# A change to a kernel

A Trainium2 kernel in Tile. Each change is traced through the code before it is run; then its result is given, and at the end why.

## The inputs

From the reference program:

~~~python
D_MODEL = 2048
BATCH = 1
SEQ = 256
DEPTH = 1
DEC_BATCH = 8
DEC_SEQ = 4
PAST_LEN = 2048
PAGE_SIZE = 128
CONV_DIM = D_MODEL // 2
CONV_GROUPS = 8
CONV_WIDTH = 3
SG_DIM = D_MODEL // 2
SG_GROUPS = 8
SG_HEAD = SG_DIM // SG_GROUPS
CHUNK = 128
D_FF = -(-8 * D_MODEL // (3 * 256)) * 256
N_MOD = 6
EPS = 1e-6
IN_SPLITS = (CONV_DIM, CONV_DIM, CONV_DIM, SG_DIM, SG_DIM, D_MODEL, D_MODEL)
IN_COLS = sum(IN_SPLITS)
kernel_name = "hybrid_shortconv_gmlp_decoder_step"
_drawn_inputs = setup_inputs
def setup_inputs(seed: int = 0) -> dict:
    key = jax.random.key(seed)
    ks = jax.random.split(key, 24)
    nrm = lambda k, shape, scale: jax.random.normal(k, shape, jnp.float32) * scale
    L = DEPTH
    return {
        "x_prompt": nrm(ks[0], (BATCH, SEQ, D_MODEL), 1.0),
        "x_sample": nrm(ks[1], (DEC_BATCH, DEC_SEQ, D_MODEL), 1.0),
        "state_conv": nrm(ks[2], (L, DEC_BATCH, CONV_WIDTH - 1, CONV_DIM), 1.0),
        "c_prompt": nrm(ks[3], (BATCH, D_MODEL), 1.0),
        "c_sample": nrm(ks[4], (DEC_BATCH, D_MODEL), 1.0),
        "g_mix": 1.0 + nrm(ks[5], (L, D_MODEL), 0.02),
        "g_ffn": 1.0 + nrm(ks[6], (L, D_MODEL), 0.02),
        "w_ada": nrm(ks[7], (L, D_MODEL, N_MOD * D_MODEL), 0.5 * D_MODEL ** -0.5),
        "b_ada": nrm(ks[8], (L, N_MOD * D_MODEL), 0.02),
        "w_in": nrm(ks[9], (L, D_MODEL, IN_COLS), D_MODEL ** -0.5),
        "w_conv": nrm(ks[10], (L, CONV_WIDTH, CONV_DIM), CONV_WIDTH ** -0.5),
        "g_v": 1.0 + nrm(ks[11], (L, SG_DIM), 0.02),
        "w_sg": nrm(ks[12], (L, SG_GROUPS, CHUNK, CHUNK), CHUNK ** -0.5),
        "b_sg": 1.0 + nrm(ks[13], (L, SG_GROUPS, CHUNK), 0.02),
        "w_pa": nrm(ks[14], (L, CONV_DIM, D_MODEL), CONV_DIM ** -0.5),
        "w_pb": nrm(ks[15], (L, SG_DIM, D_MODEL), SG_DIM ** -0.5),
        "w_out": nrm(ks[16], (L, D_MODEL, D_MODEL), D_MODEL ** -0.5),
        "w_ffn_in": nrm(ks[17], (L, D_MODEL, 2 * D_FF), D_MODEL ** -0.5),
        "w_ffn_out": nrm(ks[18], (L, D_FF, D_MODEL), D_FF ** -0.5),
        "g_final": 1.0 + nrm(ks[19], (D_MODEL,), 0.02),
    }
def setup_inputs(seed=0):
    import zlib
    import numpy as np
    out = dict(_drawn_inputs(seed))
    spreads = {}
    factors = {'g_ffn': 8.0, 'g_v': 7.889, 'b_sg': 24.519, 'g_final': 8.369}
    for name, (base, spread) in spreads.items():
        noise = np.random.default_rng([zlib.crc32(name.encode()), seed]).standard_normal(out[name].shape)
        drawn = base * np.exp(spread * noise) if base else spread * noise
        out[name] = __import__('jax').numpy.asarray(drawn.astype(out[name].dtype))
    for name, factor in factors.items():
        out[name] = (out[name] * factor).astype(out[name].dtype)
    return out
~~~

## The kernel

This version passes the check below.

~~~python
import numpy as np
import concourse.bass as bass
from concourse import mybir
F32 = mybir.dt.float32
F32R = mybir.dt.float32r
BF16 = mybir.dt.bfloat16
ALU = mybir.AluOpType
AF = mybir.ActivationFunctionType
P = 128
D = 2048
T = 288
TP = 256
TU = T + 10
NB = 8
NS = 4
NC = 9
DFF = 5632
SLOTS = 92
RAW = 7
SEG = 4
SPB = 4
GK = 0.7978845608028654
GC = 0.044715
EPS = 1e-6
C_BADA, C_GMIX, C_SEL, C_SELK, C_ID, C1_END = np.cumsum([0, 96, 16, 36, 18, 128]).tolist()
C_GFFN, C_GFIN, C_WCONV, C_STATE, C_MASK, C_MASKS, C2_END = np.cumsum([0, 16, 16, 24, 128, 128, 32]).tolist()
ADA_UNITS = [
    ("aA", (16, 16, 0, 0), 2, 4),
    ("aC", (18, 18, 2, 2), 3, 2),
    ("aD", (21, 21, 5, 5), 3, 2),
    ("aE", (24, 28, 8, 12), 4, 1),
    ("a2", (32, 36, 40, 44), 4, 1),
    ("a3", (48, 52, 56, 60), 4, 1),
    ("a4", (64, 68, 72, 76), 4, 1),
    ("a5", (80, 84, 88, 92), 4, 1),
]
TB = (0, 128, 160)
ROOTLESS = 32
LATER = 48
XCUT = (0, 2, 6, 10, 14, 16)
STREAMS = {
    "wA": (0, 2, 8),
    "wB": (2, 3, 4),
    "wX": (5, 3, 4),
    "wC": (2, 6, 2),
    "wD": (8, 8, 2),
    "pa": (0, 8, 2),
    "pb": (0, 8, 2),
    "wo": (0, 16, 1),
    "fk": (0, 4, 4),
    "fi": (0, 16, 1),
    "f0": (0, 11, 1),
    "f1": (11, 11, 1),
    "f2": (22, 11, 1),
    "f3": (33, 11, 1),
}
def decoder_kernel(tc, d):
    nc = tc.nc
    from contextlib import ExitStack
    with ExitStack() as es:
        def pool(name, bufs=1, **kw):
            return es.enter_context(tc.tile_pool(name=name, bufs=bufs, **kw))
        pc = pool("const")
        pw = pool("wstream")
        pslot = pool("slots", SLOTS)
        ptmp = pool("tmp", 5)
        pps = pool("psum", 4, space=bass.MemoryType.PSUM)
        with tc.manual_schedule(engines={nc.tensor.engine}):
            _body(tc, nc, d, pc, pw, pslot, ptmp, pps)
def _body(tc, nc, d, pc, pw, pslot, ptmp, pps):
    ids = [0]
    def nm(s):
        ids[0] += 1
        return f"{s}_{ids[0]}"
    def const(name, shape, dt=F32):
        return pc.tile(shape, dt, tag=name, name=name)
    def slot(dt=F32, shape=(P, T)):
        return pslot.tile(list(shape), dt, tag="s", name=nm("s"), padded_shape=[P, TU])
    def tmp(n=T):
        return ptmp.tile([P, n], F32, tag="t", name=nm("t"), padded_shape=[P, TU])
    def psmain():
        return pps.tile([P, 512], F32, tag="main", name=nm("pm"), bufs=4)
    def psmisc():
        return pps.tile([P, 512], F32, tag="misc", name=nm("px"), bufs=3)
    V, A, G, PE, SY = nc.vector, nc.scalar, nc.gpsimd, nc.tensor, nc.sync
    ct = const("ct", [P, 16, NC])
    A.dma_start(ct, d["c"])
    cp1 = const("cp1", [P, C1_END])
    A.dma_start(cp1, d["cpack1"])
    cp = const("cp", [P, C2_END])
    bada = cp1[:, C_BADA : C_BADA + 96]
    gmix = cp1[:, C_GMIX : C_GMIX + 16]
    gffn = cp[:, C_GFFN : C_GFFN + 16]
    gfin = cp[:, C_GFIN : C_GFIN + 16]
    wconv = cp[:, C_WCONV : C_WCONV + 24].rearrange("p (m k) -> p m k", k=3)
    state = cp[:, C_STATE : C_STATE + 128].rearrange("p (m b k) -> p m b k", m=8, k=2)
    ident = cp1[:, C_ID : C_ID + 128]
    mask = cp[:, C_MASK : C_MASK + 128]
    masks = cp[:, C_MASKS : C_MASKS + 32]
    sel = cp1[:, C_SEL : C_SEL + 36]
    selk = cp1[:, C_SELK : C_SELK + 18]
    x = const("x", [P, 16, T])
    def load_x(i):
        a, b = XCUT[i : i + 2]
        SY.dma_start(x[:, a:b, :], d["x"][:, a:b, :])
    ones = const("ones", [P, P])
    V.memset(ones, 1.0)
    mhalf = const("mhalf", [P, 16])
    V.memset(mhalf, -0.5)
    cs = const("cs", [P, 16, 32])
    V.memset(cs, 0.0)
    ctt = const("ctt", [P, 16, NC])
    A.activation(ctt, ct, AF.Tanh, scale=0.5)
    V.scalar_tensor_tensor(ctt, ctt, 1.0, ct, ALU.add, ALU.mult)
    V.tensor_scalar(cs[:, :, :NC], ctt, 0.5, None, ALU.mult)
    mod = const("mod", [P, 96, NC])
    gm1 = const("gm1", [P, 16, NC])
    gm2 = const("gm2", [P, 16, NC])
    zout = const("zout", [P, 8, 18])
    class SquareSum:
        def __init__(self):
            self.acc, self.last = None, None
        def add(self, a):
            q = tmp() if self.last is not None else ptmp.tile([P, T], F32, tag="acc", name=nm("acc"), bufs=1)
            A.activation(q, a, AF.Square)
            if self.last is not None:
                if self.acc is None:
                    self.acc = self.last
                else:
                    V.tensor_tensor(self.acc, self.acc, self.last, ALU.add)
            self.last = q
    def token_rstd(ss, n, half=False, gaps=None):
        got = {}
        steps = [lambda: sums(got, ss, 0), lambda: sums(got, ss, 3), lambda: roots(got, n, half)]
        for f, gap in zip(steps, gaps or (0, 0, 0)):
            if gaps:
                later(f, gap)
            else:
                f()
        return got
    def sums(got, ss, c):
        if c == 0:
            got["ps"] = psmisc()
        square_sum(got["ps"], ss.last if c else ss.acc, c, True, True)
    def square_sum(ps, a, c, first, last):
        for tb, o in enumerate(TB):
            PE.matmul(
                ps[:, c + tb : c + tb + 1],
                a[:, o : o + 128],
                ones[:, 0:1],
                start=first,
                stop=last,
                skip_group_check=True,
            )
    def roots(got, n, half, both=True):
        ps = got["ps"]
        r = got["r"] = ptmp.tile([P, 3], F32, tag="r", name=nm("r"), bufs=2)
        e = ptmp.tile([P, 3], F32, tag="e", name=nm("e"), bufs=2)
        V.tensor_scalar(e, ps[:, 0:3], 1.0 / n, EPS, ALU.mult, ALU.add)
        if both:
            V.scalar_tensor_tensor(e, ps[:, 3:6], 1.0 / n, e, ALU.mult, ALU.add)
        G.tensor_tensor(r, e, mhalf[:, 0:3], ALU.pow)
        if half:
            V.tensor_scalar(r, r, 0.5, None, ALU.mult)
    def rstd_bcast(got):
        r = got["r"]
        ps = psmisc()
        for tb in range(3):
            a = 0 if tb < 2 else 96
            PE.matmul(
                ps[:, TB[tb] + a : TB[tb] + 128],
                r[a:, tb : tb + 1].to_broadcast([P - a, P]),
                ident[a:, a:],
                start=True,
                stop=True,
            )
        return ps[:, :T]
    def triple(out, w, a, first, last):
        (wh, wl), (ah, al) = w, a
        PE.matmul(out, wh, ah, start=first, stop=False)
        PE.matmul(out, wh, al, start=False, stop=False)
        lh = PE.matmul(out, wl, ah, start=False, stop=last)
        since[0] += 1
        return lh
    pending, since = [], [0]
    def later(f, gap=0):
        if not pending:
            since[0] = 0
        pending.append((f, gap))
    def drain(force=False):
        while pending and (force or since[0] >= pending[0][1]):
            since[0] = 0
            pending.pop(0)[0]()
    def sam(ap):
        return ap.rearrange("p (b s) -> p b s", s=NS)
    def bc4(ap):
        return ap.unsqueeze(2).to_broadcast([P, NB, NS])
    def split(a, n=T):
        hi = slot(F32R, (P, n))
        A.copy(hi, a)
        lo = slot(F32R, (P, n))
        V.tensor_tensor(lo, a, hi.bitcast(F32), ALU.subtract)
        return hi, lo
    def normed(kt, rb):
        t = slot()
        V.tensor_tensor(t, x[:, kt, :], rb, ALU.mult)
        return t
    def modulate(ks, get, gm, sh0, out):
        hs, his = {}, {}
        def affine(k, t):
            h = tmp()
            hi = slot(F32R)
            A.activation(
                h[:, :TP], t[:, :TP], AF.Identity, bias=mod[:, sh0 + k, 0:1], scale=gm[:, k, 0:1]
            )
            V.tensor_tensor(sam(h[:, TP:]), sam(t[:, TP:]), bc4(gm[:, k, 1:]), ALU.mult)
            V.tensor_tensor(sam(h[:, TP:]), sam(h[:, TP:]), bc4(mod[:, sh0 + k, 1:]), ALU.add)
            A.copy(hi, h)
            hs[k], his[k] = h, hi
        def finish_(k):
            lo = slot(F32R)
            V.tensor_tensor(lo, hs[k], his[k].bitcast(F32), ALU.subtract)
            out[k] = (his[k], lo)
        ts = {}
        n = len(ks)
        for i in range(n + 2):
            if i < n:
                ts[i] = get(ks[i])
            if 1 <= i <= n:
                affine(ks[i - 1], ts.pop(i - 1))
            if i >= 2:
                finish_(ks[i - 2])
    def residual(m, ps, gt0):
        t = tmp()
        V.tensor_tensor(sam(t[:, TP:]), sam(ps[:, TP:T]), bc4(mod[:, gt0 + m, 1:]), ALU.mult)
        V.scalar_tensor_tensor(x[:, m, :TP], ps[:, :TP], mod[:, gt0 + m, 0:1], x[:, m, :TP], ALU.mult, ALU.add)
        V.tensor_tensor(x[:, m, TP:], t[:, TP:], x[:, m, TP:], ALU.add)
    def gelu2(a):
        q = tmp()
        A.activation(q, a, AF.Square)
        V.tensor_scalar(q, q, GC, 1.0, ALU.mult, ALU.add)
        V.tensor_tensor(q, q, a, ALU.mult)
        A.activation(q, q, AF.Tanh, scale=GK)
        V.scalar_tensor_tensor(a, q, 1.0, a, ALU.add, ALU.mult)
    class Step:
        defer = False
        raw = None
        parts = None
    class Ada(Step):
        cur = {}
        def __init__(self, unit, blk):
            self.name, self.fb, self.nq, self.nk = unit
            self.blk = blk
        def load(self):
            self.ks = 2 if self.fb[0] == self.fb[1] else 1
            n = self.nk * 512 * self.nq // self.ks
            self.raw = pw.tile([P, n], F32, tag="raw", name=nm("raw"), bufs=RAW, padded_shape=[P, 2048])
            w = 1024 if self.name == "aA" else n
            for o in range(0, n, w):
                SY.dma_start(self.raw[:, o : o + w], d[self.name][self.blk][:, o : o + w])
        def split(self):
            pass
        half = None
        def run(self):
            w, ks = self.nq * 128, self.ks
            if self.blk == 0:
                Ada.cur[self.name] = pps.tile([P, 512], F32, tag="ada", name=nm("ada"), bufs=1)
            acc = Ada.cur[self.name]
            for k in range(self.nk // ks):
                if self.half and 2 * k * ks == self.nk:
                    self.half()
                for j in range(4):
                    kt = self.blk * self.nk + k * ks + j % ks
                    o = (k * 4 + j) * w
                    PE.matmul(
                        acc[32 * j : 32 * j + 32, :w],
                        cs[:, kt, :],
                        self.raw[:, o : o + w],
                        start=(kt < ks),
                        stop=(kt >= 16 - ks),
                        tile_position=(0, 32 * j),
                        skip_group_check=True,
                    )
            if (self.blk + 1) * self.nk == 16 and not self.defer:
                self.tail()
        def tail(self, gap=3):
            w, ks, acc = self.nq * 128, self.ks, Ada.cur[self.name]
            ev = ptmp.tile([P, 512], F32, tag="ev", name=nm("ev"), bufs=1)
            A.copy(ev[:, :w], acc[:, :w])
            def rest():
                ps = psmisc()
                sl, ng = (sel, 4) if ks == 1 else (selk, 2)
                c = ng * NC
                for q in range(self.nq):
                    PE.matmul(ps[:, c * q : c * q + c], ev[:, 128 * q : 128 * q + 128], sl, start=True, stop=True)
                pv = ps[:, : c * self.nq].rearrange("p (q j i) -> p q j i", j=ng, i=NC)
                for j in range(ng):
                    f, nq = self.fb[j * ks], self.nq
                    V.tensor_tensor(
                        mod[:, f : f + nq, :],
                        pv[:, :, j, :],
                        bada[:, f : f + nq].unsqueeze(2).to_broadcast([P, nq, NC]),
                        ALU.add,
                    )
            if gap:
                later(rest, gap)
            else:
                rest()
    class Blk(Step):
        def __init__(self, name, idx, rhs, sink):
            self.name, self.idx, self.rhs, self.sink = name, idx, rhs, sink
            self.k0, self.nk, self.nm = STREAMS[name]
        def load(self):
            n = self.nk * self.nm * 128
            self.raw = pw.tile([P, n], F32, tag="raw", name=nm("raw"), bufs=RAW, padded_shape=[P, 2048])
            for a in range(0, n, self.cut or n):
                e = min(n, a + (self.cut or n))
                SY.dma_start(self.raw[:, a:e], d[self.name][self.idx][:, a:e])
        cut, width, outer = None, T, False
        def split(self, most=99):
            n = self.nk * self.nm
            nseg = -(-n // SEG)
            per = -(-n // nseg)
            self.parts = self.parts or []
            for s in range(len(self.parts), n, per):
                if most == 0:
                    return
                most -= 1
                e = min(n, s + per)
                w = (e - s) * 128
                hi = pw.tile([P, w], F32R, tag="hi", name=nm("hi"), bufs=SPB, padded_shape=[P, SEG * 128])
                A.copy(hi, self.raw[:, s * 128 : e * 128])
                lo = pw.tile([P, w], F32R, tag="lo", name=nm("lo"), bufs=SPB, padded_shape=[P, SEG * 128])
                V.tensor_tensor(lo, self.raw[:, s * 128 : e * 128], hi.bitcast(F32), ALU.subtract)
                for i in range(e - s):
                    self.parts.append((hi[:, i * 128 : i * 128 + 128], lo[:, i * 128 : i * 128 + 128]))
        def run(self):
            if self.outer:
                return self.run_outer()
            for j in range(self.nm):
                ps = psmain()
                for k in range(self.nk):
                    triple(
                        ps[:, : self.width], self.parts[j * self.nk + k], self.rhs(self.k0 + k), k == 0, k == self.nk - 1
                    )
                    if k < self.nk - 1:
                        drain()
                self.sink(self.idx * self.nm + j, ps)
                drain()
        def run_outer(self):
            pss = [psmain() for _ in range(self.nm)]
            h = self.nk // 2
            for k0 in (0, h):
                for j, ps in enumerate(pss):
                    for k in range(k0, k0 + h):
                        triple(ps[:, :T], self.parts[j * self.nk + k], self.rhs(self.k0 + k), k == 0, k == self.nk - 1)
            for j, ps in enumerate(pss):
                self.sink(self.idx * self.nm + j, ps)
            drain()
    class KBlk(Blk):
        def run(self):
            if self.idx == 0:
                S["kps"] = [psmain() if j else psmisc() for j in range(self.nm)]
            nb = 16 // self.nk
            for k in range(self.nk):
                ah, al = self.rhs(self.idx * self.nk + k)
                first, last = self.idx + k == 0, self.idx == nb - 1 and k == self.nk - 1
                for j in range(self.nm):
                    ps = S["kps"][j]
                    self.last = triple(ps[:, :TU], self.parts[k * self.nm + j], (ah, al), first, last)
                    if not last:
                        drain()
            if self.idx == nb - 1:
                drain(True)
                for j, ps in enumerate(S.pop("kps")):
                    self.sink(j, ps)
    class Do(Step):
        def __init__(self, f, gap=0):
            self.f, self.gap = f, gap
        def load(self):
            pass
        split = load
        def run(self):
            self.f()
    units = {u[0]: u for u in ADA_UNITS}
    def ada(name):
        u = units[name]
        return [Ada(u, b) for b in range(16 // u[3])]
    S = {}
    wb = const("wb", [P, 288], BF16)
    G.memset(wb, 1.0)
    idle = psmain()
    def warm(n):
        for _ in range(n):
            PE.matmul(idle[:, :T], wb[:, :P], wb, start=True, stop=True)
    def squares1():
        qs = []
        for i in range(4):
            q = pw.tile([P, 2048], F32, tag="raw", name=nm("q"), bufs=RAW)
            qs.append(q)
        def part_of(q, o, n):
            return q[:, o * T : (o + n) * T].rearrange("p (k t) -> p k t", t=T)
        q0, q4 = part_of(qs[3], 2, 2), part_of(qs[3], 0, 2)
        q1, q2, q3 = (part_of(q, 0, 4) for q in qs[:3])
        for i, q in enumerate((q0, q1, q2, q3, q4)):
            a, b = XCUT[i : i + 2]
            A.activation(q, x[:, a:b, :], AF.Square)
        V.tensor_tensor(q1[:, 0:2], q1[:, 0:2], q0, ALU.add)
        V.tensor_tensor(q1, q1, q2, ALU.add)
        V.tensor_tensor(q1, q1, q3, ALU.add)
        S["sq"] = [q1[:, i] for i in range(4)] + [q4[:, i] for i in range(2)]
    def sums1():
        got = S["r1"] = {"ps": psmisc()}
        qs = S.pop("sq")
        for i, q in enumerate(qs):
            for tb, o in enumerate(TB):
                PE.matmul(
                    got["ps"][:, tb : tb + 1],
                    q[:, o : o + 128],
                    ones[:, 0:1],
                    start=i + tb == 0,
                    stop=False,
                    skip_group_check=True,
                )
        roots(got, D, False, False)
    def norm1():
        ps = rstd_bcast(S["r1"])
        S["rb1"] = ptmp.tile([P, T], F32, tag="rb", name=nm("rb"), bufs=1)
        A.copy(S["rb1"], ps)
        mk_h1(0, 2, False).run()
    h1, xe = {}, {}
    def mk_xe():
        gm_of(0, 2)
        for k in range(2):
            a = tmp(TU)
            hi = slot(F32R, (P, TU))
            V.memset(a[:, T + NC :], 0.0)
            A.activation(a[:, :TP], x[:, k, :TP], AF.Copy, scale=gm1[:, k, 0:1])
            V.tensor_tensor(sam(a[:, TP:T]), sam(x[:, k, TP:]), bc4(gm1[:, k, 1:]), ALU.mult)
            V.tensor_copy(a[:, T : T + NC], mod[:, k, :])
            A.copy(hi, a)
            lo = slot(F32R, (P, TU))
            V.tensor_tensor(lo, a, hi.bitcast(F32), ALU.subtract)
            xe[k] = (hi, lo)
    def gm_of(k0, k1):
        V.scalar_tensor_tensor(
            gm1[:, k0:k1, :],
            mod[:, 16 + k0 : 16 + k1, :],
            1.0,
            gmix[:, k0:k1].unsqueeze(2).to_broadcast([P, k1 - k0, NC]),
            ALU.add,
            ALU.mult,
        )
    def mk_h1(k0, k1, gm=True):
        def f():
            if gm:
                gm_of(k0, k1)
            modulate(range(k0, k1), lambda k: normed(k, S["rb1"]), gm1, 0, h1)
        return Do(f)
    part, raws = {}, {}
    def sinkA(m, ps):
        t = slot(shape=(P, TU) if m < ROOTLESS else (P, T))
        part[m] = t[:, :T]
        w = T
        if m < ROOTLESS:
            raws[m], w = t, TU
        if m % 2:
            A.copy(t[:, :w], ps[:, :w])
        else:
            V.tensor_copy(t[:, :w], ps[:, :w])
    def rescale(m0, m1):
        def f():
            for m in range(m0, m1):
                t = raws.pop(m)
                G.tensor_tensor(t[:, :T], t[:, :T], S["rb1"], ALU.mult)
                A.activation(t[:, :TP], t[:, :TP], AF.Identity, bias=t[:, T : T + 1])
                V.tensor_tensor(sam(t[:, TP:T]), sam(t[:, TP:T]), bc4(t[:, T + 1 : T + NC]), ALU.add)
        return Do(f, None)
    def sinkB(m, ps):
        V.tensor_tensor(part[m], ps[:, :T], part[m], ALU.add)
    ya, yb, u2 = {}, {}, {}
    vn, wsg = {}, {}
    def sinkD(m, ps):
        a = part[m]
        V.tensor_tensor(a, ps[:, :T], a, ALU.add)
        if 32 <= m < 40:
            gelu2(a)
            if m == 32:
                S["accv"] = SquareSum()
            S["accv"].add(a)
        elif 24 <= m < 32:
            gelu2(a)
            u2[m - 24] = a
        elif m >= 40:
            A.activation(a, a, AF.Tanh, scale=0.5)
        elif m >= 16:
            mix_conv(m - 16)
    def mix_conv(j):
        b, c, hc = part.pop(j), part.pop(8 + j), part.pop(16 + j)
        z = tmp()
        V.tensor_tensor(z, c, hc, ALU.mult)
        V.tensor_copy(zout[:, j, 0:2], z[:, TP - 2 : TP])
        V.tensor_copy(zout[:, j, 2:].rearrange("p (b k) -> p b k", k=2), sam(z[:, TP:])[:, :, 2:])
        zs = ptmp.tile([P, NB, 6], F32, tag="zs", name=nm("zs"), bufs=2)
        V.tensor_copy(zs[:, :, 0:2], state[:, j])
        V.tensor_copy(zs[:, :, 2:], sam(z[:, TP:]))
        o = tmp()
        w = [wconv[:, j, k : k + 1] for k in range(3)]
        V.tensor_scalar(o[:, :TP], z[:, :TP], w[2], None, ALU.mult)
        V.scalar_tensor_tensor(o[:, 1:TP], z[:, : TP - 1], w[1], o[:, 1:TP], ALU.mult, ALU.add)
        V.scalar_tensor_tensor(o[:, 2:TP], z[:, : TP - 2], w[0], o[:, 2:TP], ALU.mult, ALU.add)
        os = sam(o[:, TP:])
        V.tensor_scalar(os, zs[:, :, 2:], w[2], None, ALU.mult)
        V.scalar_tensor_tensor(os, zs[:, :, 1:5], w[1], os, ALU.mult, ALU.add)
        V.scalar_tensor_tensor(os, zs[:, :, 0:4], w[0], os, ALU.mult, ALU.add)
        V.tensor_tensor(o, o, b, ALU.mult)
        ya[j] = split(o)
        if j == 7:
            SY.dma_start(d["o_z"], zout)
    def v_stats():
        S["rv"] = token_rstd(S["accv"], 4096, True, (1, 1, 0))
        S["gv"] = []
        for i in range(4):
            t = slot(shape=(P, 256))
            SY.dma_start(t, d["gv"][:, 256 * i : 256 * i + 256])
            S["gv"].append(t)
    def v_transpose():
        def one(i, tb):
            def f():
                rv = S["rv"]["r"]
                o = 96 if tb == 2 else 0
                ps = psmisc()
                for q in range(2):
                    a = part[32 + 2 * i + q]
                    PE.transpose(ps[:, 128 * q : 128 * q + 128], a[:, TB[tb] : TB[tb] + 128], ident)
                t = slot(shape=(P, 256))
                V.scalar_tensor_tensor(
                    t[o:], ps[o:, :256], rv[o:, tb : tb + 1], S["gv"][i][o:], ALU.mult, ALU.mult
                )
                vn[tb, i] = t
                if tb == 1:
                    SY.dma_start(d["o_vp"][:, 256 * i : 256 * i + 256], t)
                if tb == 2:
                    SY.dma_start(d["o_vs"][:, 256 * i : 256 * i + 256], t[96:])
                    for q in range(2):
                        part.pop(32 + 2 * i + q)
            return f
        for i in range(4):
            for tb in range(3):
                later(one(i, tb), 2)
    def sg_load():
        for i in range(4):
            t = slot(shape=(P, 256))
            SY.dma_start(t, d["wsg"][:, 256 * i : 256 * i + 256])
            tv = t.rearrange("p (g t) -> p g t", g=2)
            G.tensor_tensor(tv, tv, mask.unsqueeze(1).to_broadcast([P, 2, P]), ALU.mult)
            b = slot(shape=(P, 256))
            SY.dma_start(b, d["bsg"][:, 256 * i : 256 * i + 256])
            wsg[i] = (tv, b.rearrange("p (g t) -> p g t", g=2))
        t = slot(shape=(P, 256))[96:]
        SY.dma_start(t, d["wsgs"])
        tv = t.rearrange("p (g t) -> p g t", g=8)
        G.tensor_tensor(tv, tv, masks[96:].unsqueeze(1).to_broadcast([32, 8, 32]), ALU.mult)
        wsg["s"] = tv
    def spatial(g):
        def f():
            i, q = g // 2, g % 2
            sl = slice(128 * q, 128 * q + 128)
            w, b = wsg[i]
            ps = psmisc()
            PE.matmul(ps[:, 0:128], vn[0, i][:, sl], w[:, q, :], start=True, stop=True)
            PE.matmul(ps[:, 128:256], vn[1, i][:, sl], w[:, q, :], start=True, stop=True)
            PE.matmul(ps[:, 256:288], vn[2, i][96:, sl], wsg["s"][:, g, :], start=True, stop=True)
            t = tmp()
            V.tensor_tensor(
                t[:, :TP].rearrange("p (n t) -> p n t", n=2),
                ps[:, :TP].rearrange("p (n t) -> p n t", n=2),
                b[:, q, :].unsqueeze(1).to_broadcast([P, 2, P]),
                ALU.add,
            )
            V.tensor_tensor(
                sam(t[:, TP:]), sam(ps[:, TP:T]), b[:, q, :NS].unsqueeze(1).to_broadcast([P, NB, NS]), ALU.add
            )
            V.scalar_tensor_tensor(t, t, 0.5, u2[g], ALU.mult, ALU.mult)
            yb[g] = split(t)
            part.pop(24 + g)
            if q:
                wsg.pop(i)
                for tb in range(3):
                    vn.pop((tb, i))
        return Do(f)
    m1, mg = {}, {}
    def sink_pa(m, ps):
        a = part.pop(40 + m)
        V.scalar_tensor_tensor(a, a, 1.0, ps[:, :T], ALU.add, ALU.mult)
        m1[m] = a
    def sink_pb(m, ps):
        b = part.pop(56 + m)
        V.scalar_tensor_tensor(b, b, 1.0, ps[:, :T], ALU.add, ALU.mult)
        a = m1.pop(m)
        V.tensor_tensor(a, a, b, ALU.add)
        mg[m] = split(a)
    def half_gt():
        V.tensor_scalar(mod[:, 32:48, :], mod[:, 32:48, :], 0.5, None, ALU.mult)
    def sink_wo(m, ps):
        residual(m, ps, 32)
        if m == 0:
            S["acc2"] = SquareSum()
        S["acc2"].add(x[:, m, :])
        if m == 8:
            V.scalar_tensor_tensor(
                gm2, mod[:, 64:80, :], 1.0, gffn.unsqueeze(2).to_broadcast([P, 16, NC]), ALU.add, ALU.mult
            )
        for k in range(2 * m - 16, 2 * m - 14) if m >= 8 else ():
            a = tmp(TU)
            A.activation(a[:, :TP], x[:, k, :TP], AF.Copy, scale=gm2[:, k, 0:1])
            G.tensor_tensor(sam(a[:, TP:T]), sam(x[:, k, TP:]), bc4(gm2[:, k, 1:]), ALU.mult)
            G.tensor_copy(a[:, T : T + NC], mod[:, 48 + k, :])
            G.memset(a[:, T + NC :], 0.0)
            xg[k] = split(a, TU)
    h2, xg = {}, {}
    def rstd2():
        S["r2"] = token_rstd(S["acc2"], D, gaps=(6, 3, 0))
    def norm2():
        ps = rstd_bcast(S["r2"])
        S["rb2"] = ptmp.tile([P, T], F32, tag="rb", name=nm("rb"), bufs=1)
        A.copy(S["rb2"], ps)
    def mk_h2(k0, k1):
        def f():
            modulate(range(k0, k1), lambda k: normed(k, S["rb2"]), gm2, 48, h2)
        return Do(f)
    act = {}
    def sink_fi(i, ps):
        f, up = i // 2, i % 2
        if not up:
            S["gate"] = ps
            return
        pg = S.pop("gate")
        t = tmp()
        A.activation(t, pg[:, :T], AF.Tanh, scale=0.5)
        V.scalar_tensor_tensor(t, t, 1.0, pg[:, :T], ALU.add, ALU.mult)
        V.scalar_tensor_tensor(t, t, 0.5, ps[:, :T], ALU.mult, ALU.mult)
        act[f] = split(t)
    def sink_fk(i, ps):
        w = ptmp.tile([P, NC], F32, tag="w9", name=nm("w9"), bufs=2)
        A.copy(w, ps[:, T : T + NC])
        t = slot()
        V.tensor_tensor(t, ps[:, :T], S["rb2"], ALU.mult)
        V.tensor_scalar(t[:, :TP], t[:, :TP], w[:, 0:1], None, ALU.add)
        V.tensor_tensor(sam(t[:, TP:]), sam(t[:, TP:]), bc4(w[:, 1:]), ALU.add)
        sink_fi(i, t)
    def sink_fo(q):
        def f(m, ps):
            residual(m, ps, 80)
            if q == 3:
                if m == 0:
                    S["acc3"] = SquareSum()
                S["acc3"].add(x[:, m, :])
                A.activation(x[:, m, :], x[:, m, :], AF.Copy, scale=gfin[:, m : m + 1])
        return f
    def finish():
        rb = rstd_bcast(token_rstd(S["acc3"], D))
        cuts = (0, 1, 2, 4, 6, 8, 10, 12, 14, 16)
        for i, j in zip(cuts, cuts[1:]):
            v = x[:, i:j, :]
            V.tensor_tensor(v, v, rb.unsqueeze(1).to_broadcast([P, j - i, T]), ALU.mult)
            SY.dma_start(d["o_y"][:, i:j, :], v)
    rh1 = h1.__getitem__
    def at(main, plan):
        out, n = [], 0
        for s in main:
            out.append(s)
            if isinstance(s, Blk):
                n += 1
                out += plan.pop(n, [])
        assert not plan
        return out
    aA, aC, aD, aE = ada("aA"), ada("aC"), ada("aD"), ada("aE")
    aA[3].defer = True
    wA = [Blk("wA", i, (xe if i < ROOTLESS // 8 else h1).__getitem__, sinkA) for i in range(9)]
    wB = [Blk("wB", i, rh1, lambda m, ps: sinkB(LATER + m, ps)) for i in range((72 - LATER) // 4)]
    wX = [Blk("wX", i, rh1, lambda m, ps: sinkB(LATER + m, ps)) for i in range((72 - LATER) // 4)]
    wC = [Blk("wC", i, rh1, sinkB) for i in range(LATER // 2)]
    for b in wA[: ROOTLESS // 8]:
        b.width = TU
    wA[0].cut, wA[1].cut, wA[2].cut = 512, 1024, 1024
    steps = [Do(lambda: warm(36)), aA[0], Do(lambda: warm(10)), aA[1], Do(lambda: warm(14)), aA[2], Do(lambda: warm(16)), aA[3]]
    steps += [Do(lambda: warm(2)), Do(lambda: aA[3].tail(0)), Do(mk_xe), Do(lambda: warm(12))]
    def root():
        later(sums1, 8)
        later(norm1, 6)
    plan = {2: [Do(root, None)], 6: aC[:4], 8: aC[4:] + [mk_h1(2, 5)]}
    for i in range(4):
        plan[5 + i] = [rescale(8 * i, 8 * i + 8)] + plan.get(5 + i, [])
    steps += at(wA, plan)
    steps += at(wB, {2: aD[:4], 4: aD[4:] + [mk_h1(5, 8)]})
    steps += at(wX + wC, {3: aE[:4], 8: aE[4:8], 13: aE[8:12], 18: aE[12:] + [mk_h1(8, 12), mk_h1(12, 16)]})
    def wD(m0, m1):
        return [Blk("wD", i, rh1, sinkD) for i in range(m0 // 2, m1 // 2)]
    first = wD(32, 40)
    first[0].outer = True
    steps2 = first + wD(24, 26) + [Do(v_stats)] + wD(26, 32)
    for j in range(0, 8, 2):
        steps2 += wD(j, j + 2) + wD(8 + j, 10 + j) + wD(16 + j, 18 + j)
    steps2 += wD(40, 44) + [Do(v_transpose)] + wD(44, 72) + [Do(sg_load)]
    sp = {2 + i // 2 + i % 2 * 0: [] for i in range(8)}
    for g in range(8):
        sp[2 + g // 2].append(spatial(g))
    steps2 += at([Blk("pa", i, ya.__getitem__, sink_pa) for i in range(8)], sp)
    steps2 += [Blk("pb", i, yb.__getitem__, sink_pb) for i in range(8)]
    steps2 += [Blk("wo", i, mg.__getitem__, sink_wo) for i in range(16)]
    a2, a3, a4, a5 = ada("a2"), ada("a3"), ada("a4"), ada("a5")
    visits = [a2[:4], a2[4:8], a2[8:12], a2[12:] + [Do(half_gt)]]
    visits += [a3[:4], a3[4:8], a3[8:12], a3[12:], a4[:4], a4[4:8], a4[8:12], a4[12:]]
    steps += at(steps2, dict(zip((2, 7, 12, 17, 22, 26, 30, 34, 39, 44, 49, 54), visits)))
    steps.append(Do(rstd2))
    def ffin(q):
        fi = [Blk("fi", i - 4, h2.__getitem__, lambda j, ps: sink_fi(j + 4, ps)) for i in range(max(4, 22 * q), 22 * q + 22)]
        return fi
    def ffout(q):
        return [Blk(f"f{q}", i, act.__getitem__, sink_fo(q)) for i in range(16)]
    fk = [KBlk("fk", i, xg.__getitem__, sink_fk) for i in range(4)]
    nxt = ffin(1)
    steps += [fk[0], Do(norm2, 6), mk_h2(0, 6), fk[1], mk_h2(6, 11), fk[2], mk_h2(11, 16), fk[3]]
    steps += at(ffin(0) + nxt[:2], {2: a5[:4], 6: a5[4:8], 10: a5[8:12], 14: a5[12:]})
    for q in range(3):
        steps += ffout(q) + nxt[2:]
        nxt = ffin(q + 2) if q < 2 else []
        steps += nxt[:2]
    steps += ffout(3) + [Do(finish, None)]
    AHEAD = RAW
    n = len(steps)
    stream = [s for s in steps if not isinstance(s, Do)]
    pos = {id(s): i for i, s in enumerate(stream)}
    for s in stream[:4]:
        s.load()
    load_x(0)
    for s in stream[4:6]:
        s.load()
    load_x(1)
    load_x(2)
    stream[6].load()
    load_x(3)
    load_x(4)
    squares1()
    SY.dma_start(cp, d["cpack2"])
    blks = [s for s in stream if isinstance(s, Blk)]
    nxt, cur = 0, 0
    for s in steps:
        if isinstance(s, Do):
            if pending and s.gap is not None:
                later(s.run, s.gap)
            else:
                s.run()
            continue
        i = pos[id(s)]
        if i + AHEAD < len(stream):
            stream[i + AHEAD].load()
        while (
            nxt < len(blks)
            and blks[nxt].raw is not None
            and nxt <= cur + 1
            and not (blks[nxt].defer and blks[nxt] is not s)
        ):
            blks[nxt].split()
            nxt += 1
        s.run()
        if isinstance(s, Blk):
            cur += 1
def _pack(w, k0, nk, nmt):
    c = w.shape[1]
    b = w[k0 * P : (k0 + nk) * P].reshape(nk, P, c // (nmt * P), nmt, P)
    return np.ascontiguousarray(b.transpose(2, 1, 3, 0, 4)).reshape(c // (nmt * P), P, nmt * nk * P)
def _feat(v):
    return np.ascontiguousarray(v.reshape(-1, P).T)
def kernel(**inputs):
    import concourse.bacc as _bacc
    import concourse.tile as _tile
    from concourse.bass_utils import run_bass_kernel_spmd as _run
    a = {k: np.asarray(v) for k, v in inputs.items()}
    arr = {}
    xall = np.concatenate([a["x_prompt"][0], a["x_sample"].reshape(NB * NS, D)], 0)
    arr["x"] = np.ascontiguousarray(xall.reshape(T, 16, P).transpose(2, 1, 0))
    call = np.concatenate([a["c_prompt"], a["c_sample"]], 0)
    arr["c"] = np.ascontiguousarray(call.reshape(NC, 16, P).transpose(2, 1, 0))
    wsg = a["w_sg"][0]
    tt = np.arange(P)
    mask = (tt[:, None] <= tt[None, :]).astype(np.float32)
    r = np.arange(32)
    masks = np.zeros((P, 32), np.float32)
    masks[96:] = (r[:, None] // NS == r[None, :] // NS) & (r[:, None] <= r[None, :])
    sel = np.zeros((P, 36), np.float32)
    selk = np.zeros((P, 18), np.float32)
    for j in range(4):
        for i in range(NC):
            sel[32 * j + i, NC * j + i] = 1
            selk[32 * j + i, NC * (j // 2) + i] = 1
    arr["cpack1"] = np.ascontiguousarray(np.concatenate([_feat(a["b_ada"][0]), _feat(a["g_mix"][0]), sel, selk, np.eye(P, dtype=np.float32)], 1))
    arr["cpack2"] = np.ascontiguousarray(
        np.concatenate(
            [
                _feat(a["g_ffn"][0]),
                _feat(a["g_final"]),
                a["w_conv"][0].reshape(3, 8, P).transpose(2, 1, 0).reshape(P, 24),
                a["state_conv"][0].reshape(NB, 2, 8, P).transpose(3, 2, 0, 1).reshape(P, 128),
                mask,
                masks,
            ],
            1,
        )
    )
    arr["gv"] = np.ascontiguousarray(np.broadcast_to(a["g_v"][0][None], (P, 1024)))
    arr["bsg"] = np.ascontiguousarray(np.broadcast_to(a["b_sg"][0].reshape(1, 1024), (P, 1024)))
    arr["wsg"] = np.ascontiguousarray(wsg.transpose(2, 0, 1)).reshape(P, 1024)
    ws4 = wsg[:, :NS, :NS].transpose(2, 0, 1)
    arr["wsgs"] = np.ascontiguousarray(np.tile(ws4, (NB, 1, NB))).reshape(32, 256)
    wada = a["w_ada"][0]
    for name, fb, nq, nk in ADA_UNITS:
        w = nq * P
        cols = [wada[:, f * P : f * P + w].reshape(16, P, w) for f in fb]
        if fb[0] == fb[1]:
            s = np.stack([c[j % 2 :: 2] for j, c in enumerate(cols)], 2)
            nk //= 2
        else:
            s = np.stack(cols, 2)
        nb = s.shape[0] // nk
        s = s.reshape(nb, nk, P, 4 * w).transpose(0, 2, 1, 3)
        arr[name] = np.ascontiguousarray(s).reshape(nb, P, nk * 4 * w)
    src = {
        "wA": a["w_in"][0],
        "wB": a["w_in"][0][:, LATER * P :],
        "wX": a["w_in"][0][:, LATER * P :],
        "wC": a["w_in"][0][:, : LATER * P],
        "wD": a["w_in"][0],
        "pa": a["w_pa"][0],
        "pb": a["w_pb"][0],
        "wo": a["w_out"][0],
    }
    wfi = a["w_ffn_in"][0].reshape(D, 2, DFF // P, P)
    src["fi"] = np.ascontiguousarray(wfi.transpose(0, 2, 1, 3)).reshape(D, 2 * DFF)
    for q in range(4):
        src[f"f{q}"] = a["w_ffn_out"][0]
    fk = src["fi"][:, : 4 * P].reshape(4, 4, P, 4 * P).transpose(0, 2, 1, 3)
    arr["fk"] = np.ascontiguousarray(fk).reshape(4, P, 16 * P)
    src["fi"] = src["fi"][:, 4 * P :]
    for name, (k0, nk, nmt) in STREAMS.items():
        if name != "fk":
            arr[name] = _pack(src[name], k0, nk, nmt)
    outs = {"o_y": (P, 16, T), "o_z": (P, 8, 18), "o_vp": (P, 1024), "o_vs": (32, 1024)}
    nc = _bacc.Bacc("TRN2", target_bir_lowering=False, num_devices=1, dynamic_dma_scratch_size=1024)
    d = {}
    for k, v in arr.items():
        d[k] = nc.dram_tensor(f"in_{k}", v.shape, mybir.dt.from_np(v.dtype), kind="ExternalInput").ap()
    for k, s in outs.items():
        d[k] = nc.dram_tensor(k, s, F32, kind="ExternalOutput").ap()
    with _tile.TileContext(nc) as tc:
        decoder_kernel(tc, d)
    res = _run(nc, [{f"in_{k}": v for k, v in arr.items()}], core_ids=[0]).results[0]
    y = res["o_y"].reshape(P, 16, T).transpose(2, 1, 0).reshape(T, D)
    z = res["o_z"].reshape(P, 8, 18).transpose(2, 1, 0).reshape(18, 1024)
    return (
        np.ascontiguousarray(y[:TP]).reshape(1, TP, D),
        np.ascontiguousarray(y[TP:]).reshape(NB, NS, D),
        np.ascontiguousarray(z[:2]).reshape(1, 1, 2, 1024),
        np.ascontiguousarray(z[2:]).reshape(1, NB, 2, 1024),
        np.ascontiguousarray(res["o_vp"]).reshape(1, 1, P, 8, P),
        np.ascontiguousarray(res["o_vs"]).reshape(1, NB, NS, 8, P),
    )
~~~

## The check

Each version is built for the chip and then run in the instruction-level simulator with its race detector on. The run must end, and the outputs must be finite and agree with the reference within bounds. A version can fail by a data race, a semaphore race, a deadlock, NaN or inf, wrong values, a read of memory that it has not written, or a refusal by the build. The simulator fills memory that was never written with NaN and refuses most reads of bytes that still belong to an earlier tile. Tile gives a tile its slot at its first write; tiles of one tag take their slots in the order in which the code first writes them, while other ready work may be reordered; a deadlock over slots is found when the kernel is built. The race detector takes semaphore waits and drains, with what follows from them, as order. Queue order serves between TensorE's matmuls and transposes, except in the row-tile case below; on another engine it does not order a compute instruction's write after an earlier compute instruction's read, whatever the distance. It also counts as data races, when nothing orders them, two engines on one PSUM bank and 32-partition quadrant, reads included; two matmuls from different row tiles of one tiling mode into one bank and quadrant; and two Pool instructions in which different Q7 cores both read or both write the same 16 partitions, the cores being counted from each operand's start partition. A wait on an engine's compute instruction covers its earlier compute instructions. Most reads of SBUF or PSUM bytes last written under another tensor's name are refused, padding included.

## Change 1, to the kernel above

~~~diff
--- before.py
+++ after.py
@@ -1,3 +1,4 @@
+import contextlib
 import numpy as np
 import concourse.bass as bass
 from concourse import mybir
@@ -283,10 +284,13 @@
                     )
             if (self.blk + 1) * self.nk == 16 and not self.defer:
                 self.tail()
-        def tail(self, gap=3):
+        def tail(self, gap=3, scaled=None, copied=None):
             w, ks, acc = self.nq * 128, self.ks, Ada.cur[self.name]
             ev = ptmp.tile([P, 512], F32, tag="ev", name=nm("ev"), bufs=1)
             A.copy(ev[:, :w], acc[:, :w])
+            if copied:
+                warm(2)
+                copied()
             def rest():
                 ps = psmisc()
                 sl, ng = (sel, 4) if ks == 1 else (selk, 2)
@@ -302,6 +306,8 @@
                         bada[:, f : f + nq].unsqueeze(2).to_broadcast([P, nq, NC]),
                         ALU.add,
                     )
+                    if scaled and j == 0:
+                        scaled()
             if gap:
                 later(rest, gap)
             else:
@@ -310,13 +316,13 @@
         def __init__(self, name, idx, rhs, sink):
             self.name, self.idx, self.rhs, self.sink = name, idx, rhs, sink
             self.k0, self.nk, self.nm = STREAMS[name]
-        def load(self):
+        def load(self, a0=0, a1=None):
             n = self.nk * self.nm * 128
-            self.raw = pw.tile([P, n], F32, tag="raw", name=nm("raw"), bufs=RAW, padded_shape=[P, 2048])
-            for a in range(0, n, self.cut or n):
+            self.raw = self.raw or pw.tile([P, n], F32, tag="raw", name=nm("raw"), bufs=RAW, padded_shape=[P, 2048])
+            for a in range(a0, a1 or n, self.cut or n):
                 e = min(n, a + (self.cut or n))
                 SY.dma_start(self.raw[:, a:e], d[self.name][self.idx][:, a:e])
-        cut, width, outer = None, T, False
+        cut, width, outer, pace = None, T, False, None
         def split(self, most=99):
             n = self.nk * self.nm
             nseg = -(-n // SEG)
@@ -346,6 +352,8 @@
                     if k < self.nk - 1:
                         drain()
                 self.sink(self.idx * self.nm + j, ps)
+                if self.pace:
+                    self.pace(j)
                 drain()
         def run_outer(self):
             pss = [psmain() for _ in range(self.nm)]
@@ -394,21 +402,25 @@
         for _ in range(n):
             PE.matmul(idle[:, :T], wb[:, :P], wb, start=True, stop=True)
     def squares1():
-        qs = []
-        for i in range(4):
-            q = pw.tile([P, 2048], F32, tag="raw", name=nm("q"), bufs=RAW)
-            qs.append(q)
+        qs = [pw.tile([P, 2048], F32, tag="raw", name=nm("q"), bufs=RAW) for _ in range(4)]
         def part_of(q, o, n):
             return q[:, o * T : (o + n) * T].rearrange("p (k t) -> p k t", t=T)
         q0, q4 = part_of(qs[3], 2, 2), part_of(qs[3], 0, 2)
         q1, q2, q3 = (part_of(q, 0, 4) for q in qs[:3])
-        for i, q in enumerate((q0, q1, q2, q3, q4)):
-            a, b = XCUT[i : i + 2]
-            A.activation(q, x[:, a:b, :], AF.Square)
-        V.tensor_tensor(q1[:, 0:2], q1[:, 0:2], q0, ALU.add)
-        V.tensor_tensor(q1, q1, q2, ALU.add)
-        V.tensor_tensor(q1, q1, q3, ALU.add)
+        def square(q, i):
+            return lambda: A.activation(q, x[:, XCUT[i] : XCUT[i + 1], :], AF.Square)
+        def add(o, q):
+            return lambda: V.tensor_tensor(o, o, q, ALU.add)
         S["sq"] = [q1[:, i] for i in range(4)] + [q4[:, i] for i in range(2)]
+        return {
+            (0, 5): square(q0, 0),
+            (1, 1): square(q1, 1),
+            (1, 3): add(q1[:, 0:2], q0),
+            (1, 4): square(q2, 2),
+            (1, 6): add(q1, q2),
+            (2, 1): square(q3, 3),
+            (2, 3): lambda: (square(q4, 4)(), add(q1, q3)()),
+        }
     def sums1():
         got = S["r1"] = {"ps": psmisc()}
         qs = S.pop("sq")
@@ -430,18 +442,33 @@
         mk_h1(0, 2, False).run()
     h1, xe = {}, {}
     def mk_xe():
-        gm_of(0, 2)
-        for k in range(2):
-            a = tmp(TU)
+        end = tmp(2 * (TU - TP)).rearrange("p (k t) -> p k t", k=2)
+        V.memset(end[:, :, T + NC - TP :], 0.0)
+        def scaled(k):
             hi = slot(F32R, (P, TU))
-            V.memset(a[:, T + NC :], 0.0)
-            A.activation(a[:, :TP], x[:, k, :TP], AF.Copy, scale=gm1[:, k, 0:1])
-            V.tensor_tensor(sam(a[:, TP:T]), sam(x[:, k, TP:]), bc4(gm1[:, k, 1:]), ALU.mult)
-            V.tensor_copy(a[:, T : T + NC], mod[:, k, :])
-            A.copy(hi, a)
+            A.activation(hi[:, :TP], x[:, k, :TP], AF.Copy, scale=gm1[:, k, 0:1])
             lo = slot(F32R, (P, TU))
-            V.tensor_tensor(lo, a, hi.bitcast(F32), ALU.subtract)
             xe[k] = (hi, lo)
+        def ends(k):
+            V.tensor_tensor(sam(end[:, k, : T - TP]), sam(x[:, k, TP:]), bc4(gm1[:, k, 1:]), ALU.mult)
+            V.tensor_copy(end[:, k, T - TP : T - TP + NC], mod[:, k, :])
+            V.tensor_copy(xe[k][0][:, TP:], end[:, k, :])
+        def rest(k):
+            hi, lo = xe[k]
+            V.scalar_tensor_tensor(
+                lo[:, :TP], x[:, k, :TP], gm1[:, k, 0:1], hi[:, :TP].bitcast(F32), ALU.mult, ALU.subtract
+            )
+            V.tensor_tensor(lo[:, TP:], end[:, k, :], hi[:, TP:].bitcast(F32), ALU.subtract)
+        def weights(n):
+            wA[0].split(n)
+        aA[3].tail(0, lambda: gm_of(0, 2), lambda: weights(1))
+        for f in (scaled, ends):
+            f(0)
+        rest(0)
+        scaled(1)
+        ends(1)
+        rest(1)
+        weights(1)
     def gm_of(k0, k1):
         V.scalar_tensor_tensor(
             gm1[:, k0:k1, :],
@@ -683,11 +710,20 @@
     wC = [Blk("wC", i, rh1, sinkB) for i in range(LATER // 2)]
     for b in wA[: ROOTLESS // 8]:
         b.width = TU
-    wA[0].cut, wA[1].cut, wA[2].cut = 512, 1024, 1024
+    wA[0].cut, wA[1].cut, wA[2].cut, wA[3].cut = 512, 1024, 1024, 1024
+    def paced(i):
+        def f(j):
+            if j % 2 == 0:
+                wA[i if j < 4 else i + 1].split(1)
+            if (i, j) in S["paced"]:
+                S["paced"].pop((i, j))()
+        return f
+    for i in range(4):
+        wA[i].pace = paced(i)
     steps = [Do(lambda: warm(36)), aA[0], Do(lambda: warm(10)), aA[1], Do(lambda: warm(14)), aA[2], Do(lambda: warm(16)), aA[3]]
-    steps += [Do(lambda: warm(2)), Do(lambda: aA[3].tail(0)), Do(mk_xe), Do(lambda: warm(12))]
+    steps += [Do(mk_xe), Do(lambda: warm(10))]
     def root():
-        later(sums1, 8)
+        later(sums1, 10)
         later(norm1, 6)
     plan = {2: [Do(root, None)], 6: aC[:4], 8: aC[4:] + [mk_h1(2, 5)]}
     for i in range(4):
@@ -734,19 +770,24 @@
     pos = {id(s): i for i, s in enumerate(stream)}
     for s in stream[:4]:
         s.load()
+    stream[4].load(0, 512)
     load_x(0)
-    for s in stream[4:6]:
-        s.load()
+    stream[4].load(512)
+    stream[5].load()
     load_x(1)
     load_x(2)
     stream[6].load()
     load_x(3)
     load_x(4)
-    squares1()
+    S["paced"] = squares1()
     SY.dma_start(cp, d["cpack2"])
     blks = [s for s in stream if isinstance(s, Blk)]
     nxt, cur = 0, 0
+    head = contextlib.ExitStack()
+    head.enter_context(tc.manual_schedule(engines={A.engine, V.engine}))
     for s in steps:
+        if s is wA[3]:
+            head.close()
         if isinstance(s, Do):
             if pending and s.gap is not None:
                 later(s.run, s.gap)
@@ -760,9 +801,10 @@
             nxt < len(blks)
             and blks[nxt].raw is not None
             and nxt <= cur + 1
-            and not (blks[nxt].defer and blks[nxt] is not s)
+            and not (blks[nxt].pace and blks[nxt] is not s)
         ):
-            blks[nxt].split()
+            if not blks[nxt].pace:
+                blks[nxt].split()
             nxt += 1
         s.run()
         if isinstance(s, Blk):
~~~

### Trace

1. The diff, hunk by hunk.
- Import: `contextlib`.
- `Ada.tail`: callbacks `copied` (after the `ev` copy, behind `warm(2)`) and `scaled` (after `mod` group j=0).
- `Blk.load`: a column range, reusing `self.raw`; new attribute `pace`.
- `Blk.run`: `self.pace(j)` after each sink.
- `squares1`: four tiles of tag `raw` (7 slots) are still declared there, but their writes become lambdas keyed (block, j).
- `mk_xe`: one `t` tile `end`, F32R slots written in two ranges, `wA[0].split(1)` twice, and the aA[3] tail.
- Steps: `wA[3].cut` is 1024; `wA[0..3].pace` is set; warm counts change; the gap of `sums1` is 10.
- Load order: wA[0] loads 0:512 first. ACT and Vector run under `manual_schedule` until step wA[3].
- The split loop: paced blocks are not split there.

2. `tail`. For aA, `fb` is (16,16,0,0), so ks=2 and ng=2. j=0 writes `mod[:, 16:18, :]` and j=1 writes `mod[:, 0:2, :]`. `scaled` calls `gm_of(0, 2)`, which reads `mod[:, 16:18, :]`, just written. `ends` reads `mod[:, k, :]` only after the tail returns. Both reads are covered by earlier writes.

3. `mk_xe` shapes. TU is 298, so `end` is [P, 2, 42] in 84 of 298 columns. The memset covers column 41, the multiply 0..31 and the copy 32..40, so all 42 are written. `hi` gets 0..255 from ACT and 256..297 from Vector; `lo` likewise gets both ranges. The operands are SBUF tiles with [P,1] scalars, which ScalarE and VectorE accept. No unwritten byte is read.

4. `load(0, 512)` and then `load(512)`. In the first call `a1` is 512 and the cut is 512, giving one DMA of 0:512. The second covers 512..2047 of the same tile. Every column is loaded once, and this closes.

5. Split counts. For wA, nk=2 and nm=8, so n=16, nseg=4 and per=4: four segments, each serving two values of j. `mk_xe` makes segments 0 and 1 of wA[0]. During wA[0], j=0 makes its segment 2, j=2 its segment 3, and j=4 and j=6 make segments 0 and 1 of wA[1]. Segment 2 is used at j=4 and segment 3 at j=6, so `parts` is always long enough when the code is traced. wA[1] and wA[2] repeat the pattern.

6. Can the delayed squares still get `raw` slots? The tile `qs[3]` holds `q0` and is first written at key (0, 5), inside wA[0].run after j=5. Raw tiles in the code's first-write order are as follows:
- stream[0..6] (aA[0..3], wA[0..2]) are loaded before the loop.
- `stream[i + AHEAD].load()` with AHEAD=7 loads stream[7..10] at steps aA[0..3], which are wA[3..6].
- Step wA[0] has i=4 and loads stream[11], which is wA[7], before `s.run()`.
- `qs[3]` at (0, 5) is therefore the thirteenth raw tile.

With RAW=7, the thirteenth tile needs six earlier tiles released: aA[0..3], wA[0] and wA[1]. With wA[0] released after its fourth segment, the seven slots hold wA[1] through wA[7].

7. When is the raw tile of wA[1] released? Its readers are the `A.copy(hi, ...)` and Vector subtract of its four segments. Segments 0 and 1 come at (0, 4) and (0, 6), and segments 2 and 3 at wA[1] j=0 and j=2. The copies at (0, 6) and in wA[1] come after the square at (0, 5) in code. `head.enter_context(tc.manual_schedule(engines={A.engine, V.engine}))` holds ACT to that order. The ACT square waits for the slot of wA[1], and that slot waits for ACT copies placed behind the square. No later raw tile can go first either, since one tag is first written in code order. This is a cycle.

The old code wrote the squares before the loop as raw tiles 8 to 11, needing only aA[0..3] released, and PE frees those without any ACT copy of a later block. Moving the writes makes the cycle. Declaring the tiles early does not help, because a tile takes its slot at its first write.

8. Does the split loop have its own order problem at wA[3]? There `cur` is 3 and `nxt` is 3. wA[3] is paced and is `s`, so no split occurs and `nxt` becomes 4. Next is wA[4]: its raw was loaded at aA[1], 4 <= cur+1 holds, and its `pace` is None because `for i in range(4)` set only wA[0..3]. `blks[nxt].split()` therefore makes all four segments of wA[4] before wA[3].run.

wA[3] has only segments 0 and 1 so far, from `paced(2)` at j=4 and j=6. Its segments 2 and 3 come at j=0 and j=2 of its own run, after the four `hi` tiles of wA[4] in tag order.

9. Tag `hi` has SPB=4 slots. The order is w3s0, w3s1, w4s0..w4s3, w3s2, w3s3. When w3s0 and w3s1 are freed by matmuls j=0..3 of wA[3], w4s0..w4s3 fill all four slots. w3s2 then needs w4s0 freed, whose readers are matmuls of wA[4]. PE is under `manual_schedule` throughout, and those matmuls follow wA[3] j=4, which reads w3s2. This is a second cycle. `head.close()` frees ACT and Vector here but not PE, so it does not open it.

10. Remaining places. `paced(3)` at j=4 calls `wA[4].split(1)` with 16 parts already made, so its range is empty. `sums1` is queued after wA[1] with gap 10. wA[2] has 16 triples in all, and drain runs after j=4 k=1 only once the sink and pace of j=4 have been called. The count reaches 10 there, after `pace(3)` ran the last squares and add, so the program order of the sums is right. PSUM `main` and `misc` use keeps its earlier form.

11. Weighing. Values, shapes and coverage close. Two slot cycles do not: the `raw` slot for the square at (0, 5) behind wA[1], met first, and the `hi` slots of wA[4] ahead of the last two segments of wA[3]. Both follow from fixed counts and orders rather than timing. The forecast is a deadlock over slots, found at build.

Verdict before the run: it deadlocks (chance of passing: 4 in 100).

### Result

The version deadlocked.

~~~text
DeadlockException: Deadlock detected!
Tile zs_924_4832 (needed by I-4833, InstTensorCopy from kernel.py::532) is waiting for a slot of tag 'zs' of pool 'tmp' (bufs=2); all of that tag's slots are held by zs_877_4560, zs_883_4605.
Tile q_12_126 (needed by I-362, InstActivation from kernel.py::411) is waiting for a slot of tag 'raw' of pool 'wstream' (bufs=7); all of that tag's slots are held by raw_13_166, raw_15_188, raw_16_212, raw_17_238, raw_29_294, raw_7_113, raw_8_118.
If the tiles on a line above must be live at the same time, raise bufs= for their tag or give some of them another tag.
  line 898, in kernel: with _tile.TileContext(nc) as tc:
~~~

## Trying a fix

Steps 6 and 7 found it: q_12_126 is `qs[3]`; holders raw_7_113 through raw_29_294 are wA[1] through wA[7]. The zs line likely follows from the stall. The four squares tiles must claim slots before the loop's loads. Steps 8 and 9's second cycle needs wA[4] held back.

~~~diff
--- before.py
+++ after.py
@@ -404,4 +404,6 @@
     def squares1():
         qs = [pw.tile([P, 2048], F32, tag="raw", name=nm("q"), bufs=RAW) for _ in range(4)]
+        for q in qs:
+            G.memset(q[:, 0:1], 0.0)
         def part_of(q, o, n):
             return q[:, o * T : (o + n) * T].rearrange("p (k t) -> p k t", t=T)
@@ -802,5 +804,5 @@
             and blks[nxt].raw is not None
             and nxt <= cur + 1
-            and not (blks[nxt].pace and blks[nxt] is not s)
+            and not ((blks[nxt].pace or blks[nxt - 1].pace) and blks[nxt] is not s)
         ):
             if not blks[nxt].pace:
~~~

The memsets make the squares tiles raw tiles 8 to 11, needing only aA[0..3] freed by TensorE; wA[3] then needs wA[0], freed at (0, 2). The guard leaves wA[4] to `paced(3)` and its own step, so `hi` order follows use. The squares overwrite every byte read later. No space is added. What remains is the nested manual order of ACT and Vector hiding another cycle or race. Chance of passing: 83 in 100.

The patched version passed the check.

The run confirms that the patch cures the slot deadlock; it was not run on a chip. Claims and guard passed together, so neither is proven alone. The four claims keep raw slots from later loads until the squares are used. The cause reads the holders as "wA[1] through wA[7]"; they are wA[1] to wA[5], aC[0] and aC[1], since `6: aC[:4]` follows wA[5].

## Why change 1 failed

The rule comes from the check text: a slot is given at the first write, in code order within a tag. In the earlier passing kernel `squares1()` wrote before the loop, so its tiles needed only aA[0..3] freed, by TensorE. The same rule decides tag `hi`: there, the old split loop made all of wA[3]'s segments before wA[4]'s.

On a chip. The build stops while the instructions are being ordered, so no program exists and nothing reaches a chip.

The trace in hindsight. The forecast was right. Steps 6 and 7 decided it: the square at (0, 5) waits behind wA[1]. Step 6 is false in two names: stream[10] and stream[11] are aC[0] and aC[1], not wA[6] and wA[7], so the slots hold wA[1] to wA[5], aC[0] and aC[1]. The count of thirteen and the wait on wA[1] are unaffected. The message settles the raw cycle. It does not name tag `hi`, so the second cycle of steps 8 and 9 was not run on its own; the code supports it, since wA[4]'s four segments precede wA[3]'s last two with SPB=4. The patched version lacks it: `blks[nxt - 1].pace` stops the split loop from splitting wA[4] while wA[3] is the current step. No step rested on left-out lines.

To carry over. When the first write of a tile in a shared tag is moved later, recount its place among that tag's first writes, and check that the release of the tiles whose slots it then needs does not wait for instructions that depend on that write or that a manually ordered engine runs after it.
